# A change to a kernel

A Trainium2 kernel in Tile for eight cores. Each change is traced through the code before it is run; then its result is given, and at the end why.

## The inputs

From the reference program:

~~~python
D_MODEL = 1024
BATCH = 1
SEQ = 1024
DEPTH = 1
CHUNK = 64
N_MIXERS = 3
RMS_EPS = 1e-6
POOL_WINDOWS = (2, 4, 8, 16)
POOL_GROUPS = 4
POOL_GROUP_DIM = D_MODEL // POOL_GROUPS
GDN_HEADS = 8
GDN_HEAD_DIM = D_MODEL // GDN_HEADS
GDN_CONV = 4
FOX_HEADS = 8
FOX_HEAD_DIM = D_MODEL // FOX_HEADS
FOX_BLOCK = 128
MOE_GROUPS = 4
MOE_EXPERTS_PER_GROUP = 4
MOE_EXPERTS = MOE_GROUPS * MOE_EXPERTS_PER_GROUP
MOE_TOP_K = 2
MOE_D_FF = D_MODEL // 2
kernel_name = "hybrid_pool_gdn_fox_hmoe"
~~~

The reference program's inputs, by name, type and shape, before any split over the cores:

~~~text
x: bfloat16 [1, 1024, 1024]
norm_mix_g: bfloat16 [1, 1024]
norm_ffn_g: bfloat16 [1, 1024]
pool_w_in: bfloat16 [1, 1024, 1024]
pool_w_grp: bfloat16 [1, 4, 256, 256]
pool_scale: bfloat16 [1, 1024]
gdn_w_in: bfloat16 [0, 1024, 4112]
gdn_conv_w: bfloat16 [0, 4, 3072]
gdn_a_log: bfloat16 [0, 8]
gdn_dt_bias: bfloat16 [0, 8]
gdn_norm_g: bfloat16 [0, 128]
gdn_w_out: bfloat16 [0, 1024, 1024]
fox_w_in: bfloat16 [0, 1024, 4104]
fox_b_f: bfloat16 [0, 8]
fox_q_norm_g: bfloat16 [0, 128]
fox_k_norm_g: bfloat16 [0, 128]
fox_w_out: bfloat16 [0, 1024, 1024]
moe_w_group: bfloat16 [1, 1024, 4]
moe_b_group: bfloat16 [1, 4]
moe_w_router: bfloat16 [1, 1024, 16]
moe_b_router: bfloat16 [1, 16]
moe_w_gate: bfloat16 [1, 16, 1024, 512]
moe_w_up: bfloat16 [1, 16, 1024, 512]
moe_w_down: bfloat16 [1, 16, 512, 1024]
~~~

## The kernel

This version passes the check below.

~~~python
import ml_dtypes
import numpy as np
from contextlib import ExitStack
import concourse.bass as bass
import concourse.tile as tile
from concourse import mybir
from concourse.masks import make_identity
from concourse.replica_groups import CoreAddress, get_dma_mask_from_physical, logical_to_physical_core_id
F32 = mybir.dt.float32
BF16 = mybir.dt.bfloat16
U32 = mybir.dt.uint32
I32 = mybir.dt.int32
ACT = mybir.ActivationFunctionType
ALU = mybir.AluOpType
AX = mybir.AxisListType
ENG = mybir.EngineType
CAP = 32
QCOL = ((0, 256), (256, 512), (512, 768), (768, 1024))
NQ = len(QCOL)
EPS = 1e-6
WINDOWS = (2, 4, 8, 16)
def input_shard_spec():
    ax = ("core_a", "core_b", "hbm")
    return {
        "moe_w_gate": (None, ax, None, None),
        "moe_w_up": (None, ax, None, None),
        "moe_w_down": (None, ax, None, None),
    }
BW = 128 + 16 + 16
def pool_tables():
    t = np.zeros((2, 128, 4, BW), np.float64)
    for v in range(2):
        for g, w in enumerate(WINDOWS):
            for i in range(128):
                n = min(i + 1, w) if v == 0 else w
                for r in range(max(0, i - w + 1), i + 1):
                    t[v, r, g, i] += 1.0 / n
                t[v, i, g, i] -= 1.0
            if v:
                for row in range(128):
                    for i in range(16):
                        if row % 16 - 16 > i - w:
                            t[v, row, g, 128 + i] = 1.0 / w
    b = t.astype(ml_dtypes.bfloat16)
    b[:, :, :, 144:160] = (t[:, :, :, 0:16] - b[:, :, :, 0:16].astype(np.float64)).astype(ml_dtypes.bfloat16)
    return b.reshape(2, 128, 4 * BW)
def kernel(tc, ins, outs):
    nc = tc.nc
    V, S, G, T, SP = nc.vector, nc.scalar, nc.gpsimd, nc.tensor, nc.sync
    x, out = ins["x"], outs[0]
    out2 = out[0] if len(out.shape) == 3 else out
    with ExitStack() as es:
        cst = es.enter_context(tc.sbuf_pool(name="cst", bufs=1))
        wrk = es.enter_context(tc.sbuf_pool(name="wrk", bufs=2))
        psp = es.enter_context(tc.psum_pool(name="psp", bufs=3))
        psx = es.enter_context(tc.psum_pool(name="psx", bufs=1))
        def sb(shape, dt, name):
            return cst.tile(shape, dt, name=name)
        def ps(shape, dt=F32):
            return psp.tile(shape, dt, name="ps", tag="ps")
        pas = [psx.tile([128, 2, 8, CAP], F32, name=f"pa{i}") for i in range(2)]
        pr = psx.tile([128, 20], F32, name="pr")
        pcs = [psx.tile([128, 512], F32, name=f"pc{i}") for i in range(2)]
        es.enter_context(tc.manual_schedule())
        xs = sb([128, 1024], BF16, "xs")
        xh = sb([16, 1024], BF16, "xh")
        win = [sb([128, 8, 256], BF16, f"win{g}") for g in range(4)]
        wgrp = sb([128, 4, 2, 256], BF16, "wgrp")
        win_v = ins["pool_w_in"][0].rearrange("(p k) c -> p k c", k=8)
        bt = sb([128, 4, BW], BF16, "bt")
        bt_d = nc.inline_tensor(pool_tables(), name="pool_tab")
        g1u = sb([128, 8], BF16, "g1u")
        scb = sb([128, 1024], BF16, "scb")
        vec = sb([128, 2, 8], BF16, "vec")
        wra = sb([128, 8, 4], BF16, "wra")
        wrb = sb([128, 8, 16], BF16, "wrb")
        bias = sb([128, 20], BF16, "bias")
        wg = [sb([128, 8, 512], BF16, f"wg{j}") for j in range(2)]
        wu = [sb([128, 8, 512], BF16, f"wu{j}") for j in range(2)]
        wd = [sb([128, 4, 1024], BF16, f"wd{j}") for j in range(2)]
        def load_win(g, k0=0, k1=8, eng=SP):
            eng.dma_start(out=win[g][:, k0:k1], in_=win_v[:, k0:k1, g * 256:(g + 1) * 256])
        def load_up(t, nm, j, eng):
            return eng.dma_start(out=t[:].rearrange("p (g e) c -> p g (e c)", g=4),
                                 in_=ins[nm][0, j].rearrange("(g p e) c -> p g (e c)", g=4, p=128))
        def load_dn(j, eng):
            return eng.dma_start(out=wd[j][:], in_=ins["moe_w_down"][0, j].rearrange("(f p) c -> p f c", p=128))
        gpe = "(g p e) -> p g e"
        S.dma_start(out=g1u[:], in_=ins["norm_mix_g"][0].rearrange("(p k) -> p k", k=8))
        S.dma_start(out=vec[:, 0].rearrange("p (g e) -> p g e", g=4), in_=ins["norm_ffn_g"][0].rearrange(gpe, g=4, p=128))
        pid = SP.partition_id()
        SP.dma_start(out=xs[:], in_=x[0, bass.ds(pid * 128, 128), :])
        SP.dma_start(out=xh[:], in_=x[0, bass.ds(((pid + 7) % 8) * 128 + 112, 16), :])
        load_win(3, 0, 4)
        load_win(3, 4, 8)
        load_win(1)
        SP.dma_start(out=bt[:].rearrange("p g c -> p (g c)"), in_=bt_d[bass.ds((pid + 7) // 8, 1)].rearrange("v p c -> (v p) c"))
        SP.dma_start(out=wgrp[:], in_=ins["pool_w_grp"][0].rearrange("g (p e) c -> p g e c", e=2))
        load_win(2)
        SP.dma_start(out=scb[:], in_=ins["pool_scale"][:, :].broadcast_to([128, 1024]))
        load_win(0)
        load_up(wg[0], "moe_w_gate", 0, SP)
        load_up(wu[0], "moe_w_up", 0, SP)
        load_dn(0, SP)
        onesb = sb([128, 128], BF16, "onesb")
        V.memset(onesb[:], 1.0)
        wtile = sb([128, 512], BF16, "wtile")
        V.memset(wtile[:], 0.0)
        epst = sb([128, 1], F32, "epst")
        V.memset(epst[:], EPS)
        onef = sb([16, 128], F32, "onef")
        V.memset(onef[:], 1.0)
        for t in pas:
            V.memset(t[:], 0.0)
        warm = sb([128, 2], F32, "warm")
        S.activation(out=warm[:, 0:1], in_=epst[:], func=ACT.Sqrt)
        def dummy(n):
            for _ in range(n):
                pw = ps([128, 512])
                T.matmul(pw[:], lhsT=wtile[:, 0:128], rhs=wtile[:], start=True, stop=True)
        dummy(7)
        G.dma_start(out=wra[:].rearrange("p (g e) c -> p g (e c)", g=4), in_=ins["moe_w_group"][0].rearrange("(g p e) c -> p g (e c)", g=4, p=128))
        G.dma_start(out=wrb[:].rearrange("p (g e) c -> p g (e c)", g=4), in_=ins["moe_w_router"][0].rearrange("(g p e) c -> p g (e c)", g=4, p=128))
        G.dma_start(out=vec[:, 1].rearrange("p (g e) -> p g e", g=4), in_=ins["pool_scale"][0].rearrange(gpe, g=4, p=128))
        idb = sb([128, 128], BF16, "idb")
        G.affine_select(out=idb[:], in_=onesb[:], pattern=[[1, 128]], compare_op=ALU.is_equal,
                        fill=0.0, base=0, channel_multiplier=-1)
        rep = sb([16, 8, 16], F32, "rep")
        G.affine_select(out=rep[:], in_=onef[:].rearrange("p (a b) -> p a b", a=8), pattern=[[0, 8], [1, 16]],
                        compare_op=ALU.is_equal, fill=0.0, base=0, channel_multiplier=-1)
        G.dma_start(out=bias[:, 0:4], in_=ins["moe_b_group"][0:1, :].broadcast_to([128, 4]))
        G.dma_start(out=bias[:, 4:20], in_=ins["moe_b_router"][0:1, :].broadcast_to([128, 16]))
        upt = sb([128, 128], BF16, "upt")
        G.affine_select(out=upt[:], in_=onesb[:], pattern=[[1, 128]], compare_op=ALU.is_gt,
                        fill=0.0, base=0, channel_multiplier=-1)
        io16 = sb([128, 16], F32, "io16")
        G.iota(io16[:], pattern=[[1, 16]], base=0, channel_multiplier=0, allow_small_or_imprecise_dtypes=True)
        iosl = sb([128, CAP], BF16, "iosl")
        G.iota(iosl[:], pattern=[[1, CAP]], base=-128, channel_multiplier=0, allow_small_or_imprecise_dtypes=True)
        L8 = sb([128, 8], F32, "L8")
        V.memset(L8[:], -3.0e38)
        xr = [sb([128, 8, 8, CAP], BF16, f"xr{j}") for j in range(2)]
        yr0 = [sb([128, 2, 512], BF16, f"yr0{b}") for b in range(2)]
        yr1 = [sb([128, 2, c1 - c0], BF16, f"yr1{q}") for q, (c0, c1) in enumerate(QCOL)]
        og = [sb([128, 8, c1 - c0], BF16, f"og{q}") for q, (c0, c1) in enumerate(QCOL)]
        cr = sb([16, 8, 2], F32, "cr")
        ca = sb([16, 8, 16], F32, "ca")
        g1f = sb([128, 8], F32, "g1f")
        V.tensor_copy(g1f[:], g1u[:])
        pm = [ps([128, 4, 128], BF16) for _ in range(2)]
        for k in range(8):
            T.transpose(pm[k // 4][:, k % 4, :], xs[:, k::8], idb[:])
        ph = ps([128, 8, 16], BF16)
        for k in range(8):
            T.transpose(ph[:, k, :], xh[:, k::8], idb[0:16, 0:16])
        ss = sb([128, 2], F32, "ss")
        junk = sb([128, 1024], BF16, "junk")
        S.activation(out=junk[:], in_=xs[:], func=ACT.Square, accum_out=ss[:, 0:1])
        xhi = [sb([128, 4, 128], BF16, f"xhi{i}") for i in range(2)]
        xlo = [sb([128, 4, 128], BF16, f"xlo{i}") for i in range(2)]
        xgh = sb([128, 8, 16], F32, "xgh")
        xhl = sb([128, 8, 32], BF16, "xhl")
        rs1 = sb([128, 2], F32, "rs1")
        xg = sb([128, 4, 128], F32, "xg")
        g1b = [g1f[:, 4 * i:4 * i + 4].unsqueeze(2).broadcast_to([128, 4, 128]) for i in range(2)]
        V.tensor_tensor(out=xhi[0][:], in0=pm[0][:], in1=g1b[0], op=ALU.mult)
        V.tensor_tensor(out=xg[:], in0=pm[1][:], in1=g1b[1], op=ALU.mult)
        V.tensor_tensor(out=xgh[:], in0=ph[:], in1=g1f[:].unsqueeze(2).broadcast_to([128, 8, 16]), op=ALU.mult)
        S.copy(xhi[1][:], xg[:])
        S.copy(xhl[:, :, 0:16], xgh[:])
        for k in range(4):
            V.scalar_tensor_tensor(out=xlo[0][:, k], in0=pm[0][:, k], scalar=g1f[:, k:k + 1], in1=xhi[0][:, k],
                                   op0=ALU.mult, op1=ALU.subtract)
        G.tensor_tensor(out=xlo[1][:], in0=xg[:], in1=xhi[1][:], op=ALU.subtract)
        V.tensor_tensor(out=xhl[:, :, 16:32], in0=xgh[:], in1=xhl[:, :, 0:16], op=ALU.subtract)
        S.activation(out=rs1[:, 0:1], in_=ss[:, 0:1], func=ACT.Sqrt, bias=epst[:], scale=1.0 / 1024)
        V.reciprocal(out=rs1[:, 0:1], in_=rs1[:, 0:1])
        S.activation(out=junk[0:16], in_=xh[:], func=ACT.Square, accum_out=ss[0:16, 1:2])
        prs = ps([128, 1])
        xT = sb([128, 8, 128], BF16, "xT")
        def rstd_halo():
            T.matmul(prs[:], lhsT=rep[:].rearrange("p a b -> p (a b)"), rhs=ss[0:16, 1:2], start=True, stop=True)
            S.activation(out=rs1[:, 1:2], in_=prs[:], func=ACT.Sqrt, bias=epst[:], scale=1.0 / 1024)
            V.reciprocal(out=rs1[:, 1:2], in_=rs1[:, 1:2])
        uh = sb([128, 4, 256], BF16, "uh")
        ul = sb([128, 4, 256], BF16, "ul")
        hh = sb([128, 4, 256], BF16, "hh")
        hl = sb([128, 4, 256], BF16, "hl")
        zh = sb([128, 4, 2, 128], BF16, "zh")
        zl = sb([128, 4, 2, 128], BF16, "zl")
        ssq = sb([128, 4], F32, "ssq")
        wgs = sb([128, 4, 2, 256], BF16, "wgs")
        def u_mm(g):
            pu = pas[(3, 1, 2, 0).index(g) % 2][:].rearrange("p i r c -> p (i r c)")[:, 0:256]
            pv = ps([128, 256])
            def own():
                for k in range(8):
                    T.matmul(pu, lhsT=xhi[k // 4][:, k % 4], rhs=win[g][:, k], start=(k == 0), stop=False)
                for k in range(8):
                    T.matmul(pu, lhsT=xlo[k // 4][:, k % 4], rhs=win[g][:, k], start=False, stop=(k == 7))
            def halo():
                for s in range(2):
                    for j in range(4):
                        T.matmul(pv[32 * j:32 * j + 32], lhsT=xhl[:, 4 * s + j], rhs=win[g][:, 4 * s + j],
                                 start=(s == 0), stop=(s == 1))
            def ev(i, p, a, b):
                S.activation(out=a[:, g], in_=p, func=ACT.Copy, scale=rs1[:, i:i + 1])
                V.scalar_tensor_tensor(out=b[:, g], in0=p, scalar=rs1[:, i:i + 1], in1=a[:, g],
                                       op0=ALU.mult, op1=ALU.subtract)
            if g == 3:
                own()
                halo()
                ev(0, pu, uh, ul)
                rstd_halo()
                ev(1, pv[:], hh, hl)
            else:
                halo()
                own()
                ev(1, pv[:], hh, hl)
                ev(0, pu, uh, ul)
        def z_mm(g):
            pz = ps([128, 2, 128])
            for ct in range(2):
                T.matmul(pz[:, ct], lhsT=uh[:, g, ct::2], rhs=bt[:, g, 0:128], start=True, stop=False)
                T.matmul(pz[:, ct, 0:16], lhsT=hh[:, g, ct::2], rhs=bt[:, g, 128:144], start=False, stop=False)
                T.matmul(pz[:, ct, 0:16], lhsT=hl[:, g, ct::2], rhs=bt[:, g, 128:144], start=False, stop=False)
                if g:
                    T.matmul(pz[:, ct, 0:16], lhsT=uh[:, g, ct::2], rhs=bt[:, g, 144:160], start=False, stop=False)
                T.matmul(pz[:, ct], lhsT=ul[:, g, ct::2], rhs=bt[:, g, 0:128], start=False, stop=True)
            S.copy(zh[:, g], pz[:])
            V.tensor_tensor(out=zl[:, g], in0=pz[:], in1=zh[:, g], op=ALU.subtract)
        def y_mm(g):
            c = slice(g * 256, (g + 1) * 256)
            py = pcs[g // 2][:, g % 2 * 256:g % 2 * 256 + 256]
            T.matmul(py, lhsT=idb[:], rhs=xs[:, c], start=True, stop=False)
            for ct in range(2):
                T.matmul(py, lhsT=zh[:, g, ct, :], rhs=wgs[:, g, ct, :], start=False, stop=(ct == 1))
            for ct in range(2):
                T.matmul(pr[:], lhsT=zh[:, g, ct, :], rhs=qh[:, g, ct, :], start=False, stop=False)
                T.matmul(pr[:], lhsT=zh[:, g, ct, :], rhs=ql[:, g, ct, :], start=False, stop=False)
                T.matmul(pr[:], lhsT=zl[:, g, ct, :], rhs=qh[:, g, ct, :], start=False, stop=(g == 0 and ct == 1))
            S.activation(out=junk[:, c], in_=py, func=ACT.Square, accum_out=ssq[:, g:g + 1])
        vf = sb([128, 2, 8], F32, "vf")
        wf = sb([128, 2, 8, 20], F32, "wf")
        wh = sb([128, 2, 8, 20], BF16, "wh")
        wl = sb([128, 2, 8, 20], BF16, "wl")
        wgT = sb([128, 4, 2, 2, 128], BF16, "wgT")
        qh = sb([128, 4, 2, 20], BF16, "qh")
        ql = sb([128, 4, 2, 20], BF16, "ql")
        def pool_prep():
            G.tensor_copy(vf[:], vec[:])
            G.tensor_tensor(out=vf[:, 1, :], in0=vf[:, 0, :], in1=vf[:, 1, :], op=ALU.mult)
            for i in (1, 0):
                vb = vf[:, i, :].unsqueeze(2)
                G.tensor_tensor(out=wf[:, i, :, 0:4], in0=wra[:], in1=vb.broadcast_to([128, 8, 4]), op=ALU.mult)
                G.tensor_tensor(out=wf[:, i, :, 4:20], in0=wrb[:], in1=vb.broadcast_to([128, 8, 16]), op=ALU.mult)
                G.tensor_copy(wh[:, i], wf[:, i])
                G.tensor_tensor(out=wl[:, i], in0=wf[:, i], in1=wh[:, i], op=ALU.subtract)
            for g in (3, 1, 2, 0):
                G.tensor_tensor(out=wgs[:, g], in0=wgrp[:, g],
                                in1=scb[:, g * 256:(g + 1) * 256].unsqueeze(1).broadcast_to([128, 2, 256]), op=ALU.mult)
        def q_tr(b):
            pt = ps([128, 2, 2, 2, 128], BF16)
            for i in range(2):
                for et in range(2):
                    for ct in range(2):
                        T.transpose(pt[:, i, et, ct, :], wgrp[:, 2 * b + i, ct, et::2], idb[:])
            if b:
                S.copy(wgT[:, 2 * b:2 * b + 2], pt[:])
            else:
                V.tensor_copy(wgT[:, 2 * b:2 * b + 2], pt[:])
        def q_mm():
            pq = ps([128, 4, 2, 20])
            for g in range(4):
                for ct in range(2):
                    for et in range(2):
                        for w in (wh, wl):
                            T.matmul(pq[:, g, ct, :], lhsT=wgT[:, g, et, ct, :], rhs=w[:, 1, 2 * g + et, :],
                                     start=(et == 0 and w is wh), stop=(et == 1 and w is wl))
            V.tensor_copy(qh[:], pq[:])
            V.tensor_tensor(out=ql[:], in0=pq[:], in1=qh[:], op=ALU.subtract)
        def x_tr():
            px = ps([128, 8, 128], BF16)
            for k in range(8):
                T.transpose(px[:, k, :], xs[:, k // 2 * 256 + k % 2:k // 2 * 256 + 256:2], idb[:])
            V.tensor_copy(xT[:], px[:])
        def prx():
            for k in range(8):
                T.matmul(pr[:], lhsT=xT[:, k], rhs=wh[:, 0, k, :], start=(k == 0), stop=False)
                T.matmul(pr[:], lhsT=xT[:, k], rhs=wl[:, 0, k, :], start=False, stop=False)
        u_mm(3)
        u_mm(1)
        pool_prep()
        z_mm(3)
        q_tr(1)
        q_tr(0)
        u_mm(2)
        x_tr()
        z_mm(1)
        q_mm()
        prx()
        y_mm(3)
        u_mm(0)
        z_mm(2)
        y_mm(1)
        z_mm(0)
        y_mm(2)
        y_mm(0)
        ec = es.enter_context(ExitStack())
        cc = ec.enter_context(tc.collective(
            replica_groups=[list(range(8))],
            shared_outs=[t[:] for t in (*xr, *yr0, *yr1, *og, cr, ca)],
            sems=6 + 2 + 2 * NQ))
        sems = cc.sems
        SB, SY, SG = 6, 8, 8 + NQ
        st = sb([128, 16], F32, "st")
        V.reduce_sum(out=st[:, 0:1], in_=ssq[:, 1:4], axis=AX.X)
        V.tensor_scalar(out=st[:, 1:2], in0=st[:, 0:1], scalar1=1.0 / 1024, scalar2=EPS, op0=ALU.mult, op1=ALU.add)
        rms = sb([128, 1], F32, "rms")
        rs2 = sb([128, 1], F32, "rs2")
        S.activation(out=rms[:], in_=ssq[:, 0:1], func=ACT.Sqrt, bias=st[:, 1:2], scale=1.0 / 1024)
        dummy(6)
        V.scalar_tensor_tensor(out=L8[:, 0:4], in0=bias[:, 0:4], scalar=rms[:], in1=pr[:, 0:4], op0=ALU.mult, op1=ALU.add)
        L16 = sb([128, 16], F32, "L16")
        V.scalar_tensor_tensor(out=L16[:], in0=bias[:, 4:20], scalar=rms[:], in1=pr[:, 4:20], op0=ALU.mult, op1=ALU.add)
        V.reciprocal(out=rs2[:], in_=rms[:])
        hn = sb([128, 1024], BF16, "hn")
        for b in range(2):
            S.activation(out=hn[:, b * 512:(b + 1) * 512], in_=pcs[b][:], func=ACT.Copy, scale=rs2[:])
        gm = sb([128, 8], F32, "gm")
        gi = sb([128, 8], U32, "gi")
        V.max(out=gm[:], in_=L8[:])
        V.max_index(out=gi[:], in_max=gm[:], in_values=L8[:])
        ne = sb([128, 4], F32, "ne")
        V.tensor_tensor(out=ne[:], in0=gi[:, 0:1].broadcast_to([128, 4]), in1=io16[:, 0:4], op=ALU.not_equal)
        el = sb([128, 16], F32, "el")
        V.scalar_tensor_tensor(out=el[:].rearrange("p (a b) -> p a b", a=4), in0=ne[:].unsqueeze(2).broadcast_to([128, 4, 4]),
                               scalar=-1.0e30, in1=L16[:].rearrange("p (a b) -> p a b", a=4), op0=ALU.mult, op1=ALU.add)
        em = sb([128, 8], F32, "em")
        ei = sb([128, 8], U32, "ei")
        V.max(out=em[:], in_=el[:])
        V.max_index(out=ei[:], in_max=em[:], in_values=el[:])
        oh = sb([128, 2, 16], F32, "oh")
        V.tensor_tensor(out=oh[:], in0=ei[:, 0:2].unsqueeze(2).broadcast_to([128, 2, 16]),
                        in1=io16[:].unsqueeze(1).broadcast_to([128, 2, 16]), op=ALU.is_equal)
        sel = sb([128, 16], BF16, "sel")
        V.tensor_tensor(out=sel[:], in0=oh[:, 0], in1=oh[:, 1], op=ALU.add)
        pp = ps([128, 32])
        T.matmul(pp[:, 0:16], lhsT=upt[:], rhs=sel[:], start=True, stop=True)
        T.matmul(pp[:, 16:32], lhsT=onesb[:], rhs=sel[:], start=True, stop=True)
        posm = sb([128, 16], BF16, "posm")
        V.scalar_tensor_tensor(out=posm[:], in0=sel[:], scalar=-128.0, in1=pp[:, 0:16], op0=ALU.mult, op1=ALU.add)
        S1 = sb([128, 2, 8, CAP], BF16, "S1")
        pv = posm[:].rearrange("p (s j) -> p j s", j=2)
        for j in range(2):
            V.tensor_tensor(out=S1[:, j], in0=pv[:, j].unsqueeze(2).broadcast_to([128, 8, CAP]),
                            in1=iosl[:].unsqueeze(1).broadcast_to([128, 8, CAP]), op=ALU.is_equal)
        cs = sb([16, 8, 2], F32, "cs")
        V.tensor_scalar(out=cs[:].rearrange("p s j -> p (s j)"), in0=pp[0:16, 16:32], scalar1=float(CAP), scalar2=1.0,
                        op0=ALU.min, op1=ALU.max)
        cc.remote_dma_broadcast_einops(cr[:], cs[:], remote_sem=sems[4], rearrange="R p S f -> S p R f")
        ds_ = [sb([128, 8, 8, CAP], BF16, f"ds{j}") for j in range(2)]
        g2f = vf[:, 0, :]
        ci = sb([1, 2, 8], I32, "ci")
        one8 = sb([1, 8], F32, "one8")
        V.memset(one8[:], 1.0)
        def widths():
            cc.wait_inc(sems[4], 16, acquire=[cr[:]])
            for j in range(2):
                V.tensor_tensor_scan(out=ci[:, j], data0=one8[:], data1=cr[0:1, :, j], initial=0.0, op0=ALU.mult, op1=ALU.add)
        for j in range(2):
            for a in range(4):
                pd = pas[a // 2] if a % 2 else ps([128, 2, 8, CAP])
                for e in range(2):
                    T.matmul(pd[:, e], lhsT=hn[:, a * 256 + e:(a + 1) * 256:2], rhs=S1[:, j], start=True, stop=True)
                k = 2 * a
                if a % 2 == 0:
                    V.tensor_tensor(out=ds_[j][:, :, k:k + 2, :].rearrange("p s e c -> p e s c"), in0=pd[:],
                                    in1=g2f[:, k:k + 2].unsqueeze(2).unsqueeze(3).broadcast_to([128, 2, 8, CAP]), op=ALU.mult)
                else:
                    for e in range(2):
                        ev = S.activation(out=ds_[j][:, :, k + e, :], in_=pd[:, e], func=ACT.Copy, scale=g2f[:, k + e:k + e + 1])
                if j == 1 and a == 3:
                    gate_ins = ev
                if j == 1 and a == 1:
                    widths()
                if a % 2:
                    kk = slice(2 * a - 2, 2 * a + 2)
                    cc.remote_dma_broadcast_einops(xr[j][:, :, kk, :].rearrange("p r k c -> p r (k c)"),
                                                   ds_[j][:, :, kk, :].rearrange("p s k c -> p s (k c)"),
                                                   remote_sem=sems[2 * j + a // 2], rearrange="R p S f -> S p R f")
        for j in range(2):
            for a in range(2):
                cc.wait_inc(sems[2 * j + a], 16, acquire=[xr[j][:, :, 4 * a:4 * a + 4, :]])
        cf = sb([16, 16], F32, "cf")
        V.tensor_copy(cf[:], pp[0:16, 16:32])
        cc.remote_dma_broadcast_einops(ca[:], cf[:], remote_sem=sems[5], repeat="R p f -> S p R f")
        cc.wait_inc(sems[5], 16, acquire=[ca[:]])
        h32 = sb([128, 1024], F32, "h32")
        for b in range(2):
            V.tensor_copy(h32[:, b * 512:(b + 1) * 512], pcs[b][:])
        c1 = T.alloc_register("c1")
        T.reg_mov(c1, 1)
        packed = [T.shape_register(j) for j in range(2)]
        def set_width(j):
            n = T.alloc_register(f"n{j}")
            T.reg_load(n, ci[0:1, j, 7:8])
            T.move_shape([packed[j]], [[(c1, n), (c1, c1), (c1, c1), (c1, c1)]])
        xc = [sb([128, 8, 8 * CAP], BF16, f"xc{j}") for j in range(2)]
        offs = []
        def load_offs(eng):
            _, o = nc.values_load_multi_w_load_instructions(ci[:, :, 0:7], engines=[eng], min_val=0, max_val=7 * CAP)
            offs[:] = [[0, *o[7 * j:7 * j + 7]] for j in range(2)]
        def pack(j):
            for r in range(8):
                V.tensor_copy(xc[j][:, :, bass.ds(offs[j][r], CAP)], xr[j][:, r])
        set_width(0)
        load_offs(ENG.DVE)
        dummy(3)
        for d in (load_up(wg[1], "moe_w_gate", 1, SP), load_up(wu[1], "moe_w_up", 1, SP), load_dn(1, SP)):
            tc.add_manual_dep(d.ins, gate_ins.ins.name, mybir.DependencyInfo(
                mybir.DependencyClass.Sync, mybir.DependencyReason.DATA), reason="dispatch goes first")
        econ = sb([128, 5], F32, "econ")
        G.memset(econ[:], float(np.e))
        gx = sb([128, 5], F32, "gx")
        ge = sb([128, 5], F32, "ge")
        G.tensor_scalar(out=gx[:, 0:4], in0=L8[:, 0:4], scalar1=gm[:, 0:1], scalar2=rs2[:], op0=ALU.subtract, op1=ALU.mult)
        G.tensor_scalar(out=gx[:, 4:5], in0=em[:, 1:2], scalar1=em[:, 0:1], scalar2=rs2[:], op0=ALU.subtract, op1=ALU.mult)
        G.tensor_tensor(out=ge[:], in0=econ[:], in1=gx[:], op=ALU.pow)
        S.activation(out=warm[:, 1:2], in_=rs2[:], func=ACT.Silu)
        V.reduce_sum(out=st[:, 4:5], in_=ge[:, 0:4], axis=AX.X)
        V.tensor_scalar(out=st[:, 6:7], in0=ge[:, 4:5], scalar1=1.0, scalar2=st[:, 4:5], op0=ALU.add, op1=ALU.mult)
        V.reciprocal(out=st[:, 7:8], in_=st[:, 6:7])
        V.tensor_scalar(out=st[:, 8:9], in0=st[:, 7:8], scalar1=ge[:, 4:5], scalar2=None, op0=ALU.mult)
        gt = sb([128, 16], F32, "gt")
        V.tensor_scalar(out=gt[:], in0=oh[:, 0], scalar1=st[:, 7:8], scalar2=None, op0=ALU.mult)
        V.scalar_tensor_tensor(out=gt[:], in0=oh[:, 1], scalar=st[:, 8:9], in1=gt[:], op0=ALU.mult, op1=ALU.add)
        Gm = sb([128, 2, 2, 8, 16], BF16, "Gm")
        gtv = gt[:].rearrange("p (s j) -> p j s", j=2)
        for j in range(2):
            for h in range(2):
                G.tensor_tensor(out=Gm[:, j, h], in0=S1[:, j, :, 16 * h:16 * h + 16],
                                in1=gtv[:, j].unsqueeze(2).broadcast_to([128, 8, 16]), op=ALU.mult)
        GT = sb([128, 4, 128], BF16, "GT")
        hh_ = [sb([128, 4, 2, 8, 16], BF16, f"hx{j}") for j in range(2)]
        def gate_up(j, f, full=False):
            fc = slice(f * 128, (f + 1) * 128)
            pa = pas[f % 2]
            for i, wt in enumerate((wg[j], wu[j])):
                for k in range(8):
                    po, xi = pa[:, i], xr[j][:, :, k, :]
                    if not full:
                        po = po.rearrange("p r c -> p (r c)").shape_from_register(packed[j])
                        xi = xc[j][:, k].shape_from_register(packed[j])
                    T.matmul(po, lhsT=wt[:, k, fc], rhs=xi, start=(k == 0), stop=(k == 7))
            sl = wrk.tile([128, 8, CAP], F32, name="sl")
            S.activation(out=sl[:], in_=pa[:, 0], func=ACT.Silu)
            if full:
                V.tensor_tensor(out=hh_[j][:, f].rearrange("p h r c -> p r h c"),
                                in0=sl[:].rearrange("p r (h c) -> p r h c", h=2),
                                in1=pa[:, 1].rearrange("p r (h c) -> p r h c", h=2), op=ALU.mult)
                return
            for r in range(8):
                o = bass.ds(offs[j][r], CAP)
                V.tensor_tensor(out=hh_[j][:, f, :, r, :],
                                in0=sl[:].rearrange("p r c -> p (r c)")[:, o].rearrange("p (h c) -> p h c", h=2),
                                in1=pa[:, 1].rearrange("p r c -> p (r c)")[:, o].rearrange("p (h c) -> p h c", h=2), op=ALU.mult)
        ys0 = [sb([128, 2, 512], BF16, f"ys0{b}") for b in range(2)]
        ys1 = [sb([128, 2, c1 - c0], BF16, f"ys1{q}") for q, (c0, c1) in enumerate(QCOL)]
        os_ = [sb([128, c1 - c0], BF16, f"os{q}") for q, (c0, c1) in enumerate(QCOL)]
        out_v = out2.rearrange("(r p) c -> p r c", p=128)
        def give_back(cc, src, dst, sem):
            cc.remote_dma_broadcast_einops(dst[:].rearrange("p a c -> p (a c)"), src[:].rearrange("p a c -> p (a c)"),
                                           remote_sem=sem, rearrange="R (S a) f -> S (R a) f")
            cc.wait_inc(sem, 16, acquire=[dst[:]])
        def down0(b, cc, sem):
            for h in range(2):
                py = ps([128, 512])
                for f in range(4):
                    T.matmul(py[:], lhsT=hh_[0][:, f, h].rearrange("p r c -> p (r c)"), rhs=wd[0][:, f, b * 512:(b + 1) * 512],
                             start=(f == 0), stop=(f == 3))
                if h == 0:
                    V.tensor_copy(ys0[b][:, h, :], py[:])
                else:
                    S.copy(ys0[b][:, h, :], py[:])
            give_back(cc, ys0[b], yr0[b], sem)
        def combine0(b):
            pb = ps([128, 512])
            for h in range(2):
                T.matmul(pb[:], lhsT=GT[:, h, :], rhs=yr0[b][:, h, :], start=(h == 0), stop=(h == 1))
            V.tensor_tensor(out=h32[:, b * 512:(b + 1) * 512], in0=pb[:], in1=h32[:, b * 512:(b + 1) * 512], op=ALU.add)
        def down1(q):
            c0, c1 = QCOL[q]
            for h in range(2):
                py = ps([128, c1 - c0])
                for f in range(4):
                    T.matmul(py[:], lhsT=hh_[1][:, f, h].rearrange("p r c -> p (r c)"), rhs=wd[1][:, f, c0:c1],
                             start=(f == 0), stop=(f == 3))
                if h == 0:
                    V.tensor_copy(ys1[q][:, h, :], py[:])
                else:
                    S.copy(ys1[q][:, h, :], py[:])
        def combine1(q, dst=None):
            c0, c1 = QCOL[q]
            pf = ps([128, c1 - c0])
            for h in range(2):
                T.matmul(pf[:], lhsT=GT[:, 2 + h, :], rhs=yr1[q][:, h, :], start=(h == 0), stop=(h == 1))
            V.tensor_tensor(out=os_[q][:] if dst is None else dst[:, c0:c1], in0=pf[:], in1=h32[:, c0:c1], op=ALU.add)
        def gather(qs, own):
            for arm in tc.SwitchCoreId([ENG.Pool, ENG.SP], n=128):
                me = arm.logical % 8
                base = arm.logical - me
                phys = [logical_to_physical_core_id(base + r, 0) for r in range(8)]
                masks = [get_dma_mask_from_physical(phys[r], phys[0]) for r in range(8)]
                a0 = CoreAddress.from_physical(phys[0])
                for q in qs:
                    c0, c1 = QCOL[q]
                    so = sems[SG + q]
                    if me == 0:
                        cc.wait_inc(so, sum(bin(m).count("1") for m in masks[1:]), acquire=[og[q][:]])
                        for o in own.pop(q, ()):
                            SP.dma_start(out=out_v[:, 0, QCOL[o][0]:QCOL[o][1]], in_=os_[o][:])
                        SP.dma_start(out=out_v[:, 1:8, c0:c1], in_=og[q][:, 1:8, :])
                    else:
                        cc.remote_dma(og[q][:, me, :], os_[q][:], remote_sem=so, pid=a0.pnc, routing_id=a0.rid,
                                      dma_engine_mask=masks[me])
        pack(0)
        pack(1)
        for f in range(4):
            gate_up(0, f)
        pg = ps([128, 4, 128], BF16)
        for j in range(2):
            for h in range(2):
                T.transpose(pg[:, 2 * j + h, :], Gm[:, j, h].rearrange("p s c -> p (s c)"), idb[:])
        V.tensor_copy(GT[:], pg[:])
        set_width(1)
        down0(0, cc, sems[SB])
        down0(1, cc, sems[SB + 1])
        for f in range(4):
            gate_up(1, f)
        for b in range(2):
            combine0(b)
        cm = sb([1, 1], I32, "cm")
        V.tensor_reduce(out=cm[:], in_=ca[0:1].rearrange("p r e -> p (r e)"), axis=AX.X, op=ALU.max)
        def back1(q):
            give_back(cc, ys1[q], yr1[q], sems[SY + q])
        for q in range(NQ):
            down1(q)
            if q < NQ - 1:
                back1(q)
        most = nc.values_load(cm[:], min_val=0, max_val=128)
        combine1(0)
        combine1(1)
        gather([0], {0: [0, 1]})
        back1(NQ - 1)
        for q in range(2, NQ):
            combine1(q)
        gather(range(1, NQ), {1: [2], 3: [3]})
        ec.close()
        groups = [list(range(8))]
        def slots(r):
            for j in range(2):
                V.scalar_tensor_tensor(out=S1[:, j], in0=pv[:, j].unsqueeze(2).broadcast_to([128, 8, CAP]), scalar=float(-CAP * r),
                                       in1=iosl[:].unsqueeze(1).broadcast_to([128, 8, CAP]), op0=ALU.add, op1=ALU.is_equal)
                for h in range(2):
                    V.tensor_tensor(out=Gm[:, j, h], in0=S1[:, j, :, 16 * h:16 * h + 16],
                                    in1=gtv[:, j].unsqueeze(2).broadcast_to([128, 8, 16]), op=ALU.mult)
            pg = ps([128, 4, 128], BF16)
            for j in range(2):
                for h in range(2):
                    T.transpose(pg[:, 2 * j + h, :], Gm[:, j, h].rearrange("p s c -> p (s c)"), idb[:])
            V.tensor_copy(GT[:], pg[:])
        def more(r):
            slots(r)
            for j in range(2):
                for k in range(8):
                    pd = ps([128, 8, CAP])
                    T.matmul(pd[:], lhsT=hn[:, k // 2 * 256 + k % 2:k // 2 * 256 + 256:2], rhs=S1[:, j], start=True, stop=True)
                    V.tensor_scalar(out=ds_[j][:, :, k, :], in0=pd[:], scalar1=g2f[:, k:k + 1], scalar2=None, op0=ALU.mult)
            with tc.collective(replica_groups=groups, shared_outs=[t[:] for t in (*xr, *yr0, *yr1)], sems=3 + NQ) as c2:
                for j in range(2):
                    c2.remote_dma_broadcast_einops(xr[j][:].rearrange("p r k c -> p r (k c)"),
                                                   ds_[j][:].rearrange("p s k c -> p s (k c)"),
                                                   remote_sem=c2.sems[0], rearrange="R p S f -> S p R f")
                c2.wait_inc(c2.sems[0], 32, acquire=[t[:] for t in xr])
                for j in range(2):
                    for f in range(4):
                        gate_up(j, f, full=True)
                for b in range(2):
                    down0(b, c2, c2.sems[1 + b])
                for q in range(NQ):
                    down1(q)
                    give_back(c2, ys1[q], yr1[q], c2.sems[3 + q])
                for b in range(2):
                    combine0(b)
                for q in range(NQ):
                    combine1(q, h32)
        with tc.If(most > CAP):
            for q in range(NQ):
                combine1(q, h32)
            for r in range(1, 128 // CAP):
                more(r)
            for q, (c0, c1) in enumerate(QCOL):
                V.tensor_copy(os_[q][:], h32[:, c0:c1])
            with tc.collective(replica_groups=groups, shared_outs=[t[:] for t in og], sems=NQ) as c3:
                for q, (c0, c1) in enumerate(QCOL):
                    c3.remote_dma_broadcast_einops(og[q][:], os_[q][:], remote_sem=c3.sems[q], repeat="R p f -> S p R f")
                for q, (c0, c1) in enumerate(QCOL):
                    c3.wait_inc(c3.sems[q], 16, acquire=[og[q][:]])
                    SP.dma_start(out=out_v[:, :, c0:c1], in_=og[q][:])
~~~

## The check

Each version is built for the chip and then run in the instruction-level simulator with its race detector on. The run must end, and the outputs must be finite and agree with the reference within bounds. A version can fail by a data race, a semaphore race, a deadlock, NaN or inf, wrong values, a read of memory that it has not written, or a refusal by the build. The simulator fills memory that was never written with NaN and refuses most reads of bytes that still belong to an earlier tile. Tile gives a tile its slot at its first write; tiles of one tag take their slots in the order in which the code first writes them, while other ready work may be reordered; a deadlock over slots is found when the kernel is built.

## Change 1, to the kernel above

~~~diff
--- before.py
+++ after.py
@@ -361,13 +361,15 @@
         cc.remote_dma_broadcast_einops(cr[:], cs[:], remote_sem=sems[4], rearrange="R p S f -> S p R f")
         ds_ = [sb([128, 8, 8, CAP], BF16, f"ds{j}") for j in range(2)]
         g2f = vf[:, 0, :]
-        ci = sb([1, 2, 8], I32, "ci")
+        ci = sb([1, 3, 8], I32, "ci")
         one8 = sb([1, 8], F32, "one8")
         V.memset(one8[:], 1.0)
+        V.memset(ci[:, 2], 0)
         def widths():
             cc.wait_inc(sems[4], 16, acquire=[cr[:]])
             for j in range(2):
                 V.tensor_tensor_scan(out=ci[:, j], data0=one8[:], data1=cr[0:1, :, j], initial=0.0, op0=ALU.mult, op1=ALU.add)
+            V.tensor_reduce(out=ci[:, 2, 7:8], in_=cr[0:1, :, 0], axis=AX.X, op=ALU.max)
         for j in range(2):
             for a in range(4):
                 pd = pas[a // 2] if a % 2 else ps([128, 2, 8, CAP])
@@ -398,43 +400,56 @@
         cc.wait_inc(sems[5], 16, acquire=[ca[:]])
         h32 = sb([128, 1024], F32, "h32")
         for b in range(2):
-            V.tensor_copy(h32[:, b * 512:(b + 1) * 512], pcs[b][:])
-        c1 = T.alloc_register("c1")
-        T.reg_mov(c1, 1)
-        packed = [T.shape_register(j) for j in range(2)]
-        def set_width(j):
-            n = T.alloc_register(f"n{j}")
-            T.reg_load(n, ci[0:1, j, 7:8])
-            T.move_shape([packed[j]], [[(c1, n), (c1, c1), (c1, c1), (c1, c1)]])
+            S.copy(h32[:, b * 512:(b + 1) * 512], pcs[b][:])
+        spk = [T.shape_register(j) for j in range(2)]
+        sin, sout = T.shape_register(2), T.shape_register(3)
+        def set_widths():
+            _, (n0, n1, w0) = nc.values_load_multi_w_load_instructions(
+                ci[:, :, 7], engines=[ENG.PE], min_val=1, max_val=8 * CAP,
+                skip_runtime_bounds_check_because="counts clipped to 1..CAP and the sums of 8 of them")
+            reg = T.alloc_register
+            k1, k8, kc, ki = reg("k1"), reg("k8"), reg("kc"), reg("ki")
+            for r, v in ((k1, 1), (k8, 8), (kc, CAP), (ki, 8 * CAP)):
+                T.reg_mov(r, v)
+            e = (k1, k1)
+            T.move_shape([*spk, sin, sout], [[(k1, n0), e, e, e], [(k1, n1), e, e, e],
+                                             [(k1, w0), (ki, k8), e, e], [(k1, w0), (kc, k8), e, e]])
         xc = [sb([128, 8, 8 * CAP], BF16, f"xc{j}") for j in range(2)]
+        hc = [sb([128, 4, 8 * CAP], BF16, f"hc{j}") for j in range(2)]
         offs = []
         def load_offs(eng):
-            _, o = nc.values_load_multi_w_load_instructions(ci[:, :, 0:7], engines=[eng], min_val=0, max_val=7 * CAP)
+            _, o = nc.values_load_multi_w_load_instructions(ci[:, 0:2, 0:7], engines=[eng], min_val=0, max_val=7 * CAP,
+                skip_runtime_bounds_check_because="sums of at most 7 counts, each clipped to 1..CAP")
             offs[:] = [[0, *o[7 * j:7 * j + 7]] for j in range(2)]
         def pack(j):
             for r in range(8):
                 V.tensor_copy(xc[j][:, :, bass.ds(offs[j][r], CAP)], xr[j][:, r])
-        set_width(0)
+        set_widths()
         load_offs(ENG.DVE)
+        pack(0)
         dummy(3)
         for d in (load_up(wg[1], "moe_w_gate", 1, SP), load_up(wu[1], "moe_w_up", 1, SP), load_dn(1, SP)):
             tc.add_manual_dep(d.ins, gate_ins.ins.name, mybir.DependencyInfo(
                 mybir.DependencyClass.Sync, mybir.DependencyReason.DATA), reason="dispatch goes first")
         econ = sb([128, 5], F32, "econ")
         G.memset(econ[:], float(np.e))
+        neg1 = sb([128, 1], F32, "neg1")
+        G.memset(neg1[:], -1.0)
         gx = sb([128, 5], F32, "gx")
         ge = sb([128, 5], F32, "ge")
         G.tensor_scalar(out=gx[:, 0:4], in0=L8[:, 0:4], scalar1=gm[:, 0:1], scalar2=rs2[:], op0=ALU.subtract, op1=ALU.mult)
         G.tensor_scalar(out=gx[:, 4:5], in0=em[:, 1:2], scalar1=em[:, 0:1], scalar2=rs2[:], op0=ALU.subtract, op1=ALU.mult)
         G.tensor_tensor(out=ge[:], in0=econ[:], in1=gx[:], op=ALU.pow)
         S.activation(out=warm[:, 1:2], in_=rs2[:], func=ACT.Silu)
-        V.reduce_sum(out=st[:, 4:5], in_=ge[:, 0:4], axis=AX.X)
-        V.tensor_scalar(out=st[:, 6:7], in0=ge[:, 4:5], scalar1=1.0, scalar2=st[:, 4:5], op0=ALU.add, op1=ALU.mult)
-        V.reciprocal(out=st[:, 7:8], in_=st[:, 6:7])
-        V.tensor_scalar(out=st[:, 8:9], in0=st[:, 7:8], scalar1=ge[:, 4:5], scalar2=None, op0=ALU.mult)
+        G.tensor_tensor(out=st[:, 4:6], in0=ge[:, 0:2], in1=ge[:, 2:4], op=ALU.add)
+        G.tensor_tensor(out=st[:, 6:7], in0=st[:, 4:5], in1=st[:, 5:6], op=ALU.add)
+        G.tensor_scalar(out=st[:, 7:8], in0=ge[:, 4:5], scalar1=1.0, scalar2=st[:, 6:7], op0=ALU.add, op1=ALU.mult)
         gt = sb([128, 16], F32, "gt")
-        V.tensor_scalar(out=gt[:], in0=oh[:, 0], scalar1=st[:, 7:8], scalar2=None, op0=ALU.mult)
-        V.scalar_tensor_tensor(out=gt[:], in0=oh[:, 1], scalar=st[:, 8:9], in1=gt[:], op0=ALU.mult, op1=ALU.add)
+        gt2 = sb([128, 16], F32, "gt2")
+        G.tensor_scalar(out=gt2[:], in0=oh[:, 1], scalar1=ge[:, 4:5], scalar2=None, op0=ALU.mult)
+        G.tensor_tensor(out=gt2[:], in0=gt2[:], in1=oh[:, 0], op=ALU.add)
+        G.tensor_tensor(out=st[:, 8:9], in0=st[:, 7:8], in1=neg1[:], op=ALU.pow)
+        G.tensor_scalar(out=gt[:], in0=gt2[:], scalar1=st[:, 8:9], scalar2=None, op0=ALU.mult)
         Gm = sb([128, 2, 2, 8, 16], BF16, "Gm")
         gtv = gt[:].rearrange("p (s j) -> p j s", j=2)
         for j in range(2):
@@ -443,28 +458,31 @@
                                 in1=gtv[:, j].unsqueeze(2).broadcast_to([128, 8, 16]), op=ALU.mult)
         GT = sb([128, 4, 128], BF16, "GT")
         hh_ = [sb([128, 4, 2, 8, 16], BF16, f"hx{j}") for j in range(2)]
-        def gate_up(j, f, full=False):
+        def gate_up(j, f, how):
             fc = slice(f * 128, (f + 1) * 128)
             pa = pas[f % 2]
             for i, wt in enumerate((wg[j], wu[j])):
                 for k in range(8):
                     po, xi = pa[:, i], xr[j][:, :, k, :]
-                    if not full:
-                        po = po.rearrange("p r c -> p (r c)").shape_from_register(packed[j])
-                        xi = xc[j][:, k].shape_from_register(packed[j])
+                    if how == "packed":
+                        po = po.rearrange("p r c -> p (r c)").shape_from_register(spk[j])
+                        xi = xc[j][:, k].shape_from_register(spk[j])
+                    elif how == "widest":
+                        po, xi = po.shape_from_register(sout), xi.shape_from_register(sin)
                     T.matmul(po, lhsT=wt[:, k, fc], rhs=xi, start=(k == 0), stop=(k == 7))
             sl = wrk.tile([128, 8, CAP], F32, name="sl")
             S.activation(out=sl[:], in_=pa[:, 0], func=ACT.Silu)
-            if full:
+            if how == "packed":
+                V.tensor_tensor(out=hc[j][:, f], in0=sl[:].rearrange("p r c -> p (r c)"),
+                                in1=pa[:, 1].rearrange("p r c -> p (r c)"), op=ALU.mult)
+            else:
                 V.tensor_tensor(out=hh_[j][:, f].rearrange("p h r c -> p r h c"),
                                 in0=sl[:].rearrange("p r (h c) -> p r h c", h=2),
                                 in1=pa[:, 1].rearrange("p r (h c) -> p r h c", h=2), op=ALU.mult)
-                return
+        def unpack(j, f0, f1):
             for r in range(8):
-                o = bass.ds(offs[j][r], CAP)
-                V.tensor_tensor(out=hh_[j][:, f, :, r, :],
-                                in0=sl[:].rearrange("p r c -> p (r c)")[:, o].rearrange("p (h c) -> p h c", h=2),
-                                in1=pa[:, 1].rearrange("p r c -> p (r c)")[:, o].rearrange("p (h c) -> p h c", h=2), op=ALU.mult)
+                V.tensor_copy(hh_[j][:, f0:f1, :, r, :],
+                              hc[j][:, f0:f1, bass.ds(offs[j][r], CAP)].rearrange("p f (h c) -> p f h c", h=2))
         ys0 = [sb([128, 2, 512], BF16, f"ys0{b}") for b in range(2)]
         ys1 = [sb([128, 2, c1 - c0], BF16, f"ys1{q}") for q, (c0, c1) in enumerate(QCOL)]
         os_ = [sb([128, c1 - c0], BF16, f"os{q}") for q, (c0, c1) in enumerate(QCOL)]
@@ -524,20 +542,22 @@
                     else:
                         cc.remote_dma(og[q][:, me, :], os_[q][:], remote_sem=so, pid=a0.pnc, routing_id=a0.rid,
                                       dma_engine_mask=masks[me])
-        pack(0)
+        gate_up(0, 0, "widest")
+        for f in range(1, 4):
+            gate_up(0, f, "packed")
+        unpack(0, 1, 4)
         pack(1)
-        for f in range(4):
-            gate_up(0, f)
         pg = ps([128, 4, 128], BF16)
         for j in range(2):
             for h in range(2):
                 T.transpose(pg[:, 2 * j + h, :], Gm[:, j, h].rearrange("p s c -> p (s c)"), idb[:])
         V.tensor_copy(GT[:], pg[:])
-        set_width(1)
+        gate_up(1, 0, "packed")
         down0(0, cc, sems[SB])
         down0(1, cc, sems[SB + 1])
-        for f in range(4):
-            gate_up(1, f)
+        for f in range(1, 4):
+            gate_up(1, f, "packed")
+        unpack(1, 0, 4)
         for b in range(2):
             combine0(b)
         cm = sb([1, 1], I32, "cm")
@@ -585,7 +605,7 @@
                 c2.wait_inc(c2.sems[0], 32, acquire=[t[:] for t in xr])
                 for j in range(2):
                     for f in range(4):
-                        gate_up(j, f, full=True)
+                        gate_up(j, f, "full")
                 for b in range(2):
                     down0(b, c2, c2.sems[1 + b])
                 for q in range(NQ):
~~~

### Trace

1. Diff inventory, in order.
 - `ci` grows to `[1, 3, 8]`. Row 2 is memset to 0, and `widths()` puts a max into `ci[:, 2, 7:8]`.
 - The `h32` copies of `pcs` move from V to S.
 - `set_width(j)` becomes `set_widths()`, which fills four shape registers in one `move_shape`.
 - `hc` is new. `load_offs` is restricted to rows 0:2 and skips its bounds check. `pack(0)` moves earlier.
 - The gate arithmetic (`st`, `gt`, `gt2`, `neg1`) moves from V to G.
 - `gate_up` takes `how`, and `unpack` is new.
 - The main order changes: "widest" for j=0, f=0; `pack(1)` after `unpack(0, 1, 4)`; `gate_up(1, 0)` before `down0`.
 - `more` passes "full".

2. Who writes `ci[0, 2, 7]`? The memset puts 0 in all eight words. After `cc.wait_inc(sems[4], 16, acquire=[cr[:]])`, `V.tensor_reduce(... in_=cr[0:1, :, 0] ... op=ALU.max)` overwrites word 7. Input is eight fp32 counts with step 2 and output is one int32, the same kind of reduction as `cm`. Each count is clipped by `min CAP, max 1`, so w0 is in 1..32. Writes and reduction are on V, and the PE load names the same tile. All three words of `ci[:, :, 7]` are therefore written first.

3. Do the shape registers describe the right bytes? `sin` is (1, w0), (256, 8). `xr[j][:, :, k, :]` steps 8*CAP = 256 elements per source core, which matches. `sout` is (1, w0), (32, 8), and `pa[:, i]` steps 32 per core. If the pairs were listed outermost first, both operands would still be walked in the same transposed order, so each product would reach the same column. The largest walk is 7*32+31 = 255 in `pa` and 8*32 = 256 moving columns, below 512. `spk[0]` and `spk[1]` carry n0 and n1, at most 256. All four are set on PE ahead of every matmul that uses them, so removing `set_width(1)` loses nothing.

4. Is `move_shape` legal with n0, n1, w0 from `values_load_multi_w_load_instructions` rather than `alloc_register`, and with four targets? The old call used allocated registers and a one-item list. The printed lines do not show what the builder accepts, so this remains an unseen point and the verdict cannot rest on it.

5. Can widest read unwritten PSUM? In `gate_up(0, 0, "widest")`, columns w0..31 of each core in `pas[0]` are untouched, but Silu and the multiply read all 256. `pas` was memset whole, and `pd = pas[a // 2]` later wrote all 512 words: a=1 into `pas[0]`, a=3 into `pas[1]`. Those leftovers are finite products of `hn` and 0/1 entries. The Trainium skill's PSUM page says that `first_mm` clears bits, not data, so the stale columns stay readable. The i=0 group also finishes before i=1's start clears the shared bank's bits.

6. Do stale columns reach the answer? A slot c at or above its core's count has no token, so `S1`, `Gm` and `GT` hold zero there, and finite garbage times zero adds nothing. This covers both widest's tail and the packed tail beyond n0, which `hc[j][:, f]` now stores in full.

7. Packed and unpack bounds. For r=0 the offset is 0; for r=3 it is the sum of three counts, at most 96; for r=7 at most 224, and 224+32 = 256 fits `hc` and `xc`. `pack` runs r in ascending order on V, so each core's tail is overwritten by the next. It writes through offs[7]+31, covering n-1. `unpack(0, 1, 4)` reads `hc[0][:, 1:4]`, written by f=1,2,3; the unwritten `hc[0][:, 0]` is skipped, and `hh_[0][:, 0]` comes from widest. `unpack(1, 0, 4)` reads four planes, all written, because `gate_up(1, 0, "packed")` ran earlier. The output `[128, 3, 2, 16]` matches the rearranged input.

8. Does the new order close a cycle?
 - PE: widths load, dummies, gate_up(0,0..3), Gm transposes, gate_up(1,0), down0.
 - V: pack(0), products f=0..3, unpack(0), pack(1), GT copy, product for (1,0), then `ys0` copies.
 - gate_up(1,0) needs `pack(1)`, behind the j=0 products and `unpack(0)`. down0 needs `unpack(0)`, earlier still. The GT copy needs the transposes, which need G's `Gm`, and G needs `oh`, `rs2`, `em`, all produced before.
 - `ps` has three slots, and `pg` is released by the GT copy before the down0 tiles need much. `sl` has two slots, each used by S then V.
 No arrow points backwards.

9. Does PE now read `xr` ahead of arrival? Previously DVE read it on the packed path; widest makes PE a reader. Every quarter is acquired by `cc.wait_inc(sems[2 * j + a], 16, acquire=[xr[j][:, :, 4 * a:4 * a + 4, :]])` before, and the matmul names that tile, so Tile supplies the wait. Later rewriting occurs only in `more`, which opens its own collective on the same `xr` tiles.

10. `h32` on S: ACT may read PSUM and writes fp32 SBUF. `pcs` has no later writer, and `combine0` reads `h32` through a tracked dependence.

11. Gate arithmetic on G: all operands are in SBUF. `st[:, 4:6]` = (ge0+ge2, ge1+ge3), and `st[:, 6:7]` adds them. `st[:, 7:8]` = (ge4+1)*sum, positive, so pow -1 is finite. `gt2` = oh1*ge4 + oh0, times that inverse, equals the old `gt`. The GPSIMD page warns that consecutive Pool instructions do not order different cores; these act on matching partitions, and Tile supplies waits between dependent instructions.

12. Space: `hc` adds 2*4*256*2 = 4096 bytes per partition, the small tiles about 130. The printed tiles sum to roughly 192,000 bytes before, well below 208 KiB. PSUM is unchanged.

13. Weighing: no access lacks a writer or an ordering, and the arithmetic is equivalent. The riskiest new access is the partial PSUM write of widest followed by a full read; the whole-bank `pd` write in `pas[a // 2]` closes it. What remains is step 4, the form of the `move_shape` arguments, which would be a build refusal. The forecast is a pass.

Verdict before the run: it passes the check (chance of passing: 83 in 100).

### Result

The version passed the check.

## Why change 1 passed

A near version read memory that it had not written, or went out of bounds:

~~~text
concourse.bass_interp.WorkerFailure: Worker process crashed during simulation: 1 (exit code 1), 2 (exit code 1), 3 (exit code 1), 4 (exit code 1), 5 (exit code 1), 6 (exit code 1), 7 (exit code 1), 8 (exit code 1)
Worker 1 raised RuntimeError: Attempt to read data for sbuf tensor ci_631 (id: 96) accessed memory that's partially uninitialized
(The other workers' errors are in this exception's `raised`, and on stderr.)
~~~

From that version to this one:

~~~diff
--- before.py
+++ after.py
@@ -365,4 +365,5 @@
         one8 = sb([1, 8], F32, "one8")
         V.memset(one8[:], 1.0)
+        V.memset(ci[:, 2], 0)
         def widths():
             cc.wait_inc(sems[4], 16, acquire=[cr[:]])
@@ -418,5 +419,5 @@
         offs = []
         def load_offs(eng):
-            _, o = nc.values_load_multi_w_load_instructions(ci[:, :, 0:7], engines=[eng], min_val=0, max_val=7 * CAP,
+            _, o = nc.values_load_multi_w_load_instructions(ci[:, 0:2, 0:7], engines=[eng], min_val=0, max_val=7 * CAP,
                 skip_runtime_bounds_check_because="sums of at most 7 counts, each clipped to 1..CAP")
             offs[:] = [[0, *o[7 * j:7 * j + 7]] for j in range(2)]
~~~

The place most likely to break was row 2 of `ci`. The tile grew to `[1, 3, 8]`, and `widths()` writes rows 0 and 1 whole but only word 7 of row 2, through `V.tensor_reduce(out=ci[:, 2, 7:8], ...)`. In the near version, words 0 to 6 of that row have no writer.

The near version loaded `ci[:, :, 0:7]`, which is 21 words, of which 14 were written. Its message says a read of `ci` "accessed memory that's partially uninitialized". It does not name the instruction, but the only other read of `ci`, the `ci[:, :, 7]` load in `set_widths()`, takes written words alone, so the `load_offs` load is the reader.

The passing version has two guards. `V.memset(ci[:, 2], 0)` writes row 2 before the reduction overwrites word 7, and `ci[:, 0:2, 0:7]` asks only for the 14 words that `offs` uses, `o[0:14]`. By the code, either guard alone covers that read; each alone is not run.

The rule is the check's own: memory that was never written is filled with NaN, and a version can fail by a read of memory that it has not written, as this load of `ci` did in the near version. In the near version the extra seven values would have entered no offset.

The other new risk, "widest" leaving PSUM columns unwritten, is closed by the earlier full writes into `pas[a // 2]` and by the zero entries of `Gm`.

On a chip. No chip run of this version is shown, and a pass in the simulator leaves that open.

The trace in hindsight. Step 2 came closest to the deciding place: it showed that words 7 of all three rows of `ci` are written first. It did not carry the check to the offset load, where the near version failed; step 1 only noted that `load_offs` was restricted to rows 0:2. The reasons for the pass are therefore sound but incomplete at the riskiest read.

Step 4 rested on unseen builder behaviour, and the result settles it: `move_shape` accepted four targets and the loaded widths n0, n1 and w0. The result also settles, at the build, the slot order in step 8; by step 3 the products land in the same columns under either shape order, so the pass does not tell which one holds. The space figure in step 12 recounts to 192,032 bytes padded, and the 4096 bytes for `hc` are right.

To carry over. When a tile gains a row that is only partly written, check every load whose slice takes all rows, such as `ci[:, :, 0:7]`, word by word against the writers, even where the extra values go unused.
